# A change to a kernel

A Trainium2 kernel in raw Bass. Each change is traced through the code before it is run; then its result is given, and at the end why.

## The inputs

From the reference program:

~~~python
D_MODEL = 1024
BATCH = 1
SEQ = 512
DEPTH = 2
HEAD_DIM = 64
A_GROUPS = ((128, 1), (512, 4), (2048, 16))
A_HEADS_PER_GROUP = 4
A_N_GROUPS = len(A_GROUPS)
A_WIDTH = A_N_GROUPS * A_HEADS_PER_GROUP * HEAD_DIM
A_OUT = A_HEADS_PER_GROUP * HEAD_DIM
BLK = 128
B_CHUNK = 128
B_GROUPS = 4
B_WIDTH = 512
B_GROUP_DIM = B_WIDTH // B_GROUPS
C_WINDOWS = (2, 4, 8, 16)
C_GROUPS = len(C_WINDOWS)
C_WIDTH = 512
C_GROUP_DIM = C_WIDTH // C_GROUPS
N_BRANCH = 3
D_FF = 2816
EPS = 1e-6
Q_OFF = 0
K_OFF = Q_OFF + A_WIDTH
V_OFF = K_OFF + A_WIDTH
UB_OFF = V_OFF + A_WIDTH
VB_OFF = UB_OFF + B_WIDTH
C_OFF = VB_OFF + B_WIDTH
G_OFF = C_OFF + C_WIDTH
IN_WIDTH = G_OFF + N_BRANCH * D_MODEL
kernel_name = "hybrid_dilated_gmlp_pool_macaron"
_drawn_inputs = setup_inputs
def setup_inputs(seed: int = 0) -> dict:
    key = jax.random.key(seed)
    ks = jax.random.split(key, 32)
    f32 = jnp.float32
    nrm = lambda k, shape, fan_in: jax.random.normal(k, shape, f32) * (fan_in ** -0.5)
    gain = lambda k, shape: 1.0 + 0.05 * jax.random.normal(k, shape, f32)
    small = lambda k, shape: 0.01 * jax.random.normal(k, shape, f32)
    L = DEPTH
    return {
        "x": jax.random.normal(ks[0], (BATCH, SEQ, D_MODEL), f32),
        "ffn1_norm": gain(ks[1], (L, D_MODEL)),
        "ffn1_w_gate": nrm(ks[2], (L, D_MODEL, D_FF), D_MODEL),
        "ffn1_w_up": nrm(ks[3], (L, D_MODEL, D_FF), D_MODEL),
        "ffn1_w_down": nrm(ks[4], (L, D_FF, D_MODEL), D_FF),
        "mix_norm": gain(ks[5], (L, D_MODEL)),
        "w_in": nrm(ks[6], (L, D_MODEL, IN_WIDTH), D_MODEL),
        "b_gate": small(ks[7], (L, N_BRANCH * D_MODEL)),
        "b_ln_g": gain(ks[8], (L, B_WIDTH)),
        "b_ln_b": small(ks[9], (L, B_WIDTH)),
        "b_w_s": nrm(ks[10], (L, B_GROUPS, B_CHUNK, B_CHUNK), B_CHUNK),
        "b_b_s": gain(ks[11], (L, B_GROUPS, B_CHUNK)),
        "c_w": nrm(ks[12], (L, C_GROUPS, C_GROUP_DIM, C_GROUP_DIM), C_GROUP_DIM),
        "c_scale": gain(ks[13], (L, C_GROUPS, C_GROUP_DIM)),
        "w_proj_a": nrm(ks[14], (L, A_OUT, D_MODEL), A_OUT),
        "w_proj_b": nrm(ks[15], (L, B_WIDTH, D_MODEL), B_WIDTH),
        "w_proj_c": nrm(ks[16], (L, C_WIDTH, D_MODEL), C_WIDTH),
        "w_out": nrm(ks[17], (L, D_MODEL, D_MODEL), D_MODEL),
        "ffn2_norm": gain(ks[18], (L, D_MODEL)),
        "ffn2_w_gate": nrm(ks[19], (L, D_MODEL, D_FF), D_MODEL),
        "ffn2_w_up": nrm(ks[20], (L, D_MODEL, D_FF), D_MODEL),
        "ffn2_w_down": nrm(ks[21], (L, D_FF, D_MODEL), D_FF),
        "final_norm": gain(ks[22], (D_MODEL,)),
    }
def setup_inputs(seed=0):
    import zlib
    import numpy as np
    out = dict(_drawn_inputs(seed))
    spreads = {}
    factors = {'b_gate': 8.0,
     'b_ln_g': 4.196,
     'b_ln_b': 31.628,
     'b_b_s': 2.793,
     'c_scale': 2.969,
     'ffn2_norm': 3.483}
    for name, (base, spread) in spreads.items():
        noise = np.random.default_rng([zlib.crc32(name.encode()), seed]).standard_normal(out[name].shape)
        drawn = base * np.exp(spread * noise) if base else spread * noise
        out[name] = __import__('jax').numpy.asarray(drawn.astype(out[name].dtype))
    for name, factor in factors.items():
        out[name] = (out[name] * factor).astype(out[name].dtype)
    return out
~~~

## The kernel

This version passes the check below. Parts that the changes do not touch are left out, as marked.

~~~python
from contextlib import ExitStack, contextmanager
import concourse.bass as bass
from concourse import mybir
F32 = mybir.dt.float32
F32R = mybir.dt.float32r
BF16 = mybir.dt.bfloat16
I32 = mybir.dt.int32
ALU = mybir.AluOpType
ACT = mybir.ActivationFunctionType
P = 128
EPS = 1e-6
HEAD_DIM = 64
HEADS = 4
GROUPS = 3
WINDOW0 = 128
RES = 4
# ... lines 17 to 22 left out
class Count:
    def __init__(self, start=0):
        self.base, self.local, self.outer = start, 0, []
    def next(self, n=1):
        self.local += n
        return self.base + self.local
    def now(self, more=0):
        return self.base + (self.local + more)
# ... lines 31 to 46 left out
def trunk(nc, x, ffn1_norm, ffn1_w_gate, ffn1_w_up, ffn1_w_down, mix_norm, w_in, b_gate, b_ln_g,
# ... lines 48 to 63 left out
    ATT = HEADS * RES
    PAIRS = ATT // 2
    NEAR = 3 * P
    HQ = P // 2
    KEYS = NEAR + 2 * P
# ... lines 69 to 72 left out
    HALF = x.shape[1] // 2
    KH = KD // 2
# ... lines 75 to 80 left out
    with ExitStack() as ctx:
# ... lines 82 to 95 left out
        masks = at("masks", 110 * KB_, RES * KEYS, BF16)
        ident = at("ident", 116 * KB_, P)
        ones = at("ones", 116 * KB_ + 512, P)
        ones_r = at("ones_r", 115 * KB_, P, F32R)
        acc_hi = at("acc_hi", 178 * KB_, S, F32R)
# ... lines 101 to 103 left out
        M = 118 * KB_
        act_hi = at("act_hi", M, UNIT_K * S, F32R)
        act_lo = at("act_lo", M + 16 * KB_, UNIT_K * S, F32R)
        s_hi = at("s_hi", M + 32 * KB_, 7 * KH * HALF, F32R)
# ... lines 108 to 148 left out
        p_tile = [at(f"p_tile{s}", M + 36 * KB_ + s * 3 * KB_, KEYS) for s in range(2)]
        pT = [at("pT0", M + 42 * KB_, KEYS), at("pT1", M + 85 * KB_, KEYS)]
# ... lines 151 to 179 left out
        psum = [ctx.enter_context(nc.psum_tensor(f"psum{s}", [P, 2 * S], F32)) for s in range(2)]
        side = [ctx.enter_context(nc.psum_tensor(f"side{s}", [P, 2 * S], F32)) for s in range(2)]
        def sem(name):
            return ctx.enter_context(nc.semaphore(name))
# ... lines 184 to 206 left out
        side_evacuated = [sem(f"side_evacuated{s}") for s in range(2)]
# ... lines 208 to 236 left out
        pT_written = sem("pT_written")
        pT_made = sem("pT_made")
        head_done = sem("head_done")
        ya_hi_made = sem("ya_hi_made")
        head_made = sem("head_made")
        y_ready = sem("y_ready")
        gate_made = sem("gate_made")
        merged_made = sem("merged_made")
        merged_hi_made = sem("merged_hi_made")
        merged_ready = sem("merged_ready")
        dve_step = sem("dve_step")
        turned = sem("turned")
        out_made = [sem(f"out_made_{e}") for e in ("dve", "act")]
        loaded7 = [sem(f"loaded7_{i}") for i in range(3)]
        t_made = sem("t_made")
        p1_copied = sem("p1_copied")
        part_made = sem("part_made")
        product_done = sem("product_done")
        s_made = sem("s_made")
        s_hi_made = sem("s_hi_made")
# ... lines 257 to 264 stand in the diff
        SUMS_AT = D - P
        OUT_BANKS = (0, 2, 0, 1)
        def index7(n):
            return n - PART_AT[1 if n < PART_AT[2] else 2]
        def buffers7(n, s0):
            i = index7(n)
            return ((raw7, raw[1 - s0], raw[s0])[i % 3], (raw7_lo, raw_lo[1 - s0], raw_lo[s0])[i % 3],
                    t7_sum[s0][i % 3], t7_lo[s0][i % 3], (hi7_0, hi7_1[s0])[i % 2])
        def home_d(d, w):
            return w, w_hi[w] if d else hi_d, w_lo[w]
        def blocks(t):
            return t[:, :].rearrange("p (h k c n) -> p h k c n", h=2, k=KH, c=2)
        def tile7(t, at_col):
            return t[:, at_col:at_col + Q].rearrange("p (k n) -> p k n", n=P)
# ... lines 279 to 281 left out
        def _(sp):
# ... lines 283 to 290 left out
            for vec in (ffn1_norm, final_norm, mix_norm, ffn2_norm, b_gate, c_scale):
                if len(vec.shape) == 1:
                    src = vec.rearrange("(k p) -> k p", p=P)
                elif len(vec.shape) == 2:
# ... lines 295 to 317 left out
            def load_ffn(layer, w_gate, w_up, w_down, opened):
                s0 = 1 - load.slot if opened else load.slot
                g0 = counts["split_made"].now() - opened
# ... lines 321 to 395 left out
        def _(pool):
            def fill(t, c):
                nc.gpsimd.memset(t, c).then_inc(consts_made, 1)
            fill(ident[:, :], 0.0)
            fill(ones[:, :], 1.0)
            pool.wait_ge(consts_made, 2)
            nc.gpsimd.affine_select(out=ident[:, :], in_=ident[:, :], compare_op=ALU.not_equal, fill=1.0,
# ... lines 403 to 405 left out
            nc.gpsimd.memset(masks[:, NEAR + P:KEYS], MASKED).then_inc(mask_step, 1)
            n = 1
            for d in range(0, P, RES):
                m2 = masks[:, NEAR + P:KEYS]
# ... lines 410 to 414 left out
            for r in range(1, RES):
                nc.gpsimd.tensor_copy(masks[:, r * KEYS + NEAR + P:(r + 1) * KEYS], masks[:, NEAR + P:KEYS]).then_inc(mask_step, 1)
                n += 1
            for r in range(RES):
                near = masks[:, r * KEYS + P:r * KEYS + NEAR]
# ... lines 420 to 424 left out
                ends = masks[:, r * KEYS:r * KEYS + P]
# ... lines 426 to 430 left out
                m1 = masks[:, r * KEYS + NEAR:r * KEYS + NEAR + P]
# ... lines 432 to 435 left out
            for layer in range(DEPTH):
                pool.wait_ge(side_evacuated[1], 5 + layer * 4 + (2 * layer + 1) * (PART_PAIRS[2][1] - PART_PAIRS[1][0]))
# ... lines 438 to 440 left out
        def _(pe):
            counts = {k: Count() for k in ("ev0", "ev1", "sv0", "sv1", "h", "acc", "act", "w_sT", "pool_split",
                                           "vb", "p", "pT", "head", "y", "merged", "unit7", "s", "acc_split")}
            counts["unit"] = Count(2)
            pe_slot = [0]
            def begin(s):
                pe.wait_ge(evacuated[s], counts[f"ev{s}"].next())
                return psum[s]
            def begin_side(s):
                pe.wait_ge(side_evacuated[s], counts[f"sv{s}"].next())
                return side[s]
# ... lines 452 to 485 left out
            def norm_sums(by_token):
                pe.wait_ge(acc_ready, counts["acc"].next(1 + KD))
                o = begin_side(0)
                pe.wait_ge(acc_split, counts["acc_split"].next())
                nc.tensor.matmul(o[:, 0:S], ones_r[:, :], acc_hi[:, :], start=True, stop=False)
# ... lines 491 to 502 left out
            def product(o, col, x, w_h, w_l):
                for k in range(KH):
                    b = slice((x * KH + k) * HALF, (x * KH + k + 1) * HALF)
                    for n, (l, r) in enumerate(((w_h, s_hi), (w_h, s_lo), (w_l, s_hi))):
# ... lines 507 to 509 left out
            def unit7(n, s0):
                s = n % 2
                o, o2 = begin(s), begin_side(s)
                _, w_lo_, _, t, hi = buffers7(n, s0)
                m = counts["unit7"].now()
# ... lines 515 to 532 left out
            def ffn(opening):
# ... lines 534 to 537 left out
                for n in range(2, 2 * PART_PAIRS[0][1]):
                    o = begin_side(1) if opening and n == 2 else begin(n % 2)
# ... lines 540 to 558 left out
            def turn_in(d, o):
                pe.wait_ge(x_loaded[d], 16)
                for c in range(2):
                    for t in range(TILES):
                        a = d * (2 * S) + t * UNIT_N + c * P
                        mm = nc.tensor.transpose(o[:, c * S + t * P:c * S + (t + 1) * P], x_in[:, a:a + P], ident[:, :])
                mm.then_inc(turned, 1)
            def keep_running(n):
                for _ in range(n):
                    nc.tensor.transpose(psum[0][:, S:S + P], ident[:, :], ident[:, :])
            keep_running(14)
            turn_in(0, begin_side(0))
            pe.wait_ge(gains_loaded, 16)
            nc.tensor.transpose(psum[0][:, 0:GAINS], vectors[0:GAINS, :], ident[0:GAINS, 0:GAINS]).then_inc(vectors_turned, 1)
            keep_running(10)
            turn_in(1, begin_side(1))
# ... lines 575 to 577 left out
            for q in range(D_PAIRS):
                if q == 1:
                    turn_in(2, begin(1))
                elif q == 2:
                    turn_in(3, begin_side(0))
# ... lines 583 to 596 left out
            nc.tensor.transpose(begin_side(1)[:, 0:N_VEC], vectors[0:N_VEC, :], ident[0:N_VEC, 0:N_VEC]).then_inc(vectors_turned, 1)
            for layer in range(DEPTH):
# ... lines 599 to 602 left out
                pe.wait_ge(head_made, counts["head"].now(1))
                pe.wait_ge(params_loaded, 16 * 5 + layer * (16 * 5))
                o = begin_side(1)
                for g in range(KB):
                    mm = nc.tensor.transpose(o[:, g * P:(g + 1) * P], w_s[:, g * P:(g + 1) * P], ident[:, :])
# ... lines 608 to 610 left out
                def pool_out(s):
                    pe.wait_ge(pool_split, counts["pool_split"].next())
                    o = begin_side(s)
# ... lines 614 to 639 left out
                def mix_chunks(s):
                    o = begin_side(s)
# ... lines 642 to 648 left out
                def turn_values(u):
                    pe.wait_ge(evacuated[u % 2], counts[f"ev{u % 2}"].now(1))
                    o = begin_side(V_SIDES[u])
                    for r in range(RES):
                        for c in range(2):
                            mm = nc.tensor.transpose(o[:, r * UNIT_N + c * P:r * UNIT_N + (c + 1) * P],
                                                     vT[u][:, c * S + r * P:c * S + (r + 1) * P], ident[:, :])
# ... lines 656 to 675 left out
                counts["ev0"].next(PHASE // (3 * KD) - 1)
                stream = dict(at=0, w=None)
                def project_to(end):
                    for q in range(stream["at"], end):
                        h, k, n = q // (3 * KD), q // 3 % KD, q % 3
                        c = h % 2
                        if q % (3 * KD) == 0:
                            pe.wait_ge(evacuated[0], free + max(h - 1, 0))
                            if c == 0:
                                stream["w"] = unit()
                        whi, wlo = stream["w"]
                        l, r = ((whi, h_hi), (whi, h_lo), (wlo, h_hi))[n]
                        mm = nc.tensor.matmul(psum[0][:, c * S:(c + 1) * S], l[:, k * UNIT_N + c * P:k * UNIT_N + (c + 1) * P],
                                              r[:, k * S:(k + 1) * S], start=(k == 0 and n == 0), stop=(k == KD - 1 and n == 2))
                        if k == KD - 1 and n == 2:
                            mm.then_inc(half_done if c == 0 else unit_done, 1)
                    stream["at"] = end
                def score_pair(n):
                    jp, r = divmod(n, RES)
                    t = qk[jp]
                    outs = (begin_side(0), begin(1))
                    if n == RES:
                        pe.wait_ge(evacuated[0], free + 6)
                    q, k = r * P, GROUPS * S
                    for h, k0, k1, col in ((0, 0, NEAR, 0), (1, P, NEAR, P), (1, NEAR, S, 0)):
                        for b in range(2):
                            nc.tensor.matmul(outs[b][h * HQ:(h + 1) * HQ, col:col + k1 - k0],
                                             t[rows_of(b), q + h * HQ:q + (h + 1) * HQ], t[rows_of(b), k + k0:k + k1],
                                             start=True, stop=True)
                    for g in range(1, GROUPS):
                        q, k = g * S + r * P, (GROUPS + g) * S + r * P
                        col = NEAR + (g - 1) * P
                        for h in range(2):
                            for b in range(2):
                                mm = nc.tensor.matmul(outs[b][h * HQ:(h + 1) * HQ, col:col + P],
                                                      t[rows_of(b), q + h * HQ:q + (h + 1) * HQ], t[rows_of(b), k:k + P],
                                                      start=True, stop=True)
                                if g == GROUPS - 1 and h == 1:
                                    mm.then_inc((side_done[0], scored_b)[b], 1)
                def turn_pair(n):
                    pe.wait_ge(p_made, counts["p"].next())
                    if n == 0:
                        pe.wait_ge(side_evacuated[1], counts["sv1"].now(1))
                    for c in range(KEYS // P):
# ... lines 720 to 733 stand in the diff
                    for m, (g, t, c0, q0, q1) in enumerate(parts):
                        for b in range(2):
                            col = t * A_WIDTH + g * A_OUT + (2 * jp + b) * HEAD_DIM
                            mm = nc.tensor.matmul(side[1][rows_of(b), KEYS + q0:KEYS + q1], v[:, col:col + HEAD_DIM],
# ... lines 738 to 752 stand in the diff
                        pe.wait_ge(head_made, counts["head"].now(1))
                    columns(begin(0), unit(), ya_hi, ya_lo, range(KA), True, True).then_inc(unit_done, 1)
                    columns(begin(1), unit(), yc_hi, yc_lo, range(KB), True, True).then_inc(unit_done, 1)
                pe.wait_ge(y_ready, counts["y"].next(2))
                project(True)
                with rounds(pe, D_PAIRS - 1, counts, unit=6, ev0=3, ev1=3):
                    for s in (0, 1, 0):
                        columns(begin(s), unit(), h_hi, h_lo, range(KD), True, True).then_inc(unit_done, 1)
                    project()
                counts["merged"].next(D_PAIRS)
                def need_merged(k):
                    if k % 2 == 0:
                        pe.wait_ge(merged_ready, counts["merged"].now(k // 2 + 1 - D_PAIRS))
                for s in OUT_BANKS:
                    o = begin(s) if s < 2 else begin_side(0)
# ... lines 768 to 772 left out
            def turn(t, k0, k1):
                o = (side + psum)[t]
                for k in range(k0, k1):
                    mm = nc.tensor.transpose(o[:, k * P:(k + 1) * P], xT[:, k * S + t * P:k * S + (t + 1) * P], ident[:, :])
                return mm
            pe.wait_ge(h_ready, counts["h"].next(D_PAIRS - 1))
            for t in range(TILES):
                begin_side(t) if t < 2 else begin(t - 2)
                turn(t, 0, KD - 2)
            pe.wait_ge(acc_ready, counts["acc"].next(1 + KD))
            token_sums(psum[1], SUMS_AT).then_inc(sums_made, 1)
# ... lines 784 to 789 left out
        def _(act):
            counts = {k: Count(1) for k in ("ev0", "ev1", "se0", "se1")}
            counts |= {k: Count() for k in ("unit", "raw0", "raw1", "act", "sd0", "sd1", "ln", "yb", "neg",
                                            "pT_written", "head", "merged", "unit7", "l0", "l1", "l2", "t", "s")}
            slot = [0]
            def split(k=UNIT_K, n=UNIT_N, parts=1, home=None, before=0):
# ... lines 796 to 798 left out
                act.wait_ge(unit_done, counts["unit"].now(2 - before))
                nc.scalar.activation((home[0] if home else w_hi[s])[:, 0:k * n], raw[s][:, 0:k * n], ACT.Copy).then_inc(hi_made, 1)
            def taken(s):
                if s < 2:
                    act.wait_ge(evacuated[s], counts[f"ev{s}"].next())
                else:
                    act.wait_ge(side_evacuated[s - 2], counts[f"se{s - 2}"].next())
            norms = [0]
            def sum_hi():
                norms[0] += 1
                act.wait_ge(acc_ready, norms[0] * (1 + KD))
                nc.scalar.activation(acc_hi[:, :], acc[:, :], ACT.Copy).then_inc(acc_hi_made, 1)
            def input_hi(gain, d):
                for c in range(2):
                    a = bass.ds(d * (2 * S) + c * S, S)
                    mm = nc.scalar.activation(h_hi[:, a], xT[:, a], ACT.Copy,
# ... lines 815 to 833 left out
            def root(cols=None):
                counts["sd0"].next()
                act.wait_ge(side_evacuated[0], counts["se0"].next())
# ... lines 837 to 843 left out
            def ffn(layer, gain, last):
                g0 = counts["unit"].now()
                opening = layer == 0 and not last
                s0 = 1 - slot[0] if last else slot[0]
                def sums_hi(made, which):
                    act.wait_ge(s_made, counts["s"].now(made))
                    for q in which:
                        a = slice(q * KH * HALF, (q + 1) * KH * HALF)
                        nc.scalar.activation(s_hi[:, a], s_sum[:, a], ACT.Copy).then_inc(s_hi_made, 1)
                def silu():
                    nc.scalar.activation(gs[:, :], gs[:, :], ACT.Silu).then_inc(silu_made, 1)
                def inner(i):
# ... lines 856 to 865 left out
                    if opening and i == 1:
                        act.wait_ge(side_evacuated[1], counts["se1"].next())
# ... lines 868 to 875 left out
                def inner_hi(i):
                    act.wait_ge(act_made, counts["act"].next())
                    nc.scalar.activation(pair(act_hi, i), us[:, :], ACT.Copy).then_inc(act_hi_made, 1)
                def done(n):
                    act.wait_ge(unit_done, g0 + n + 3)
                def hi(dst, src):
                    nc.scalar.activation(dst, src, ACT.Copy).then_inc(hi_made, 1)
# ... lines 883 to 896 left out
                def up_hi(i):
# ... lines 898 to 900 left out
                    nc.scalar.activation(pair(act_hi, i), us[:, :], ACT.Copy).then_inc(act_hi_made, 1)
                def split_d(k, d):
                    r, w, _ = home_d(d, slot[0])
                    slot[0] = 1 - slot[0]
                    if d == 1:
                        act.wait_ge(loaded7[0], counts["l0"].next(16))
                    else:
                        act.wait_ge(raw_loaded[r], counts[f"raw{r}"].next(16))
                    act.wait_ge(unit_done, counts["unit"].now(2))
# ... lines 910 to 914 left out
                for b, (p0, p1) in enumerate(PART_PAIRS):
                    n0, k = PART_AT[b], 2 * (p1 - p0)
                    if b > 0:
                        for n in range(n0, n0 + k):
                            m = counts["unit7"].now()
# ... lines 920 to 924 left out
                            elif n % 2:
                                counts["ev0"].next()
                                act.wait_ge(side_evacuated[0], counts["se0"].next())
# ... lines 928 to 931 left out
                            nc.scalar.activation(p1_copy, side[n % 2][:, S:S + HALF], ACT.Copy).then_inc(p1_copied, 1)
# ... lines 933 to 946 left out
                    for d in range(D_PAIRS):
# ... lines 948 to 952 left out
                        elif not final:
# ... lines 954 to 956 left out
                        elif not last or layer < DEPTH - 1:
# ... lines 958 to 961 left out
                        elif last and layer == DEPTH - 1:
# ... lines 963 to 973 left out
            nc.scalar.activation(ones_r[:, :], ones[:, :], ACT.Copy)
            def first_weights(q):
                a = slice(q * 2 * UNIT_N, (q + 1) * 2 * UNIT_N)
                act.wait_ge(first_loaded[q], 16)
                nc.scalar.activation(w_hi[0][:, a], raw[0][:, a], ACT.Copy).then_inc(first_hi, 1)
            first_weights(0)
            act.wait_ge(vectors_turned, 1)
            nc.scalar.activation(table[:, 0:GAINS], psum[0][:, 0:GAINS], ACT.Copy).then_inc(table_made, 1)
            act.wait_ge(table_made, 1)
            X_IN = (side[0], side[1], psum[1], side[0])
            def first_input(d, c):
                if c == 0:
                    act.wait_ge(turned, d + 1)
                nc.scalar.activation(h_hi[:, (2 * d + c) * S:(2 * d + c + 1) * S], X_IN[d][:, c * S:(c + 1) * S], ACT.Copy,
                                     scale=table[:, T_FFN1 + 2 * d + c:T_FFN1 + 2 * d + c + 1]).then_inc(first_h_hi, 1)
            def keep(d, taken_):
                act.wait_ge(first_h, 2 * d + 2)
                nc.scalar.activation(pair(xT, d), X_IN[d][:, :], ACT.Copy).then_inc(taken_, 1)
# ... lines 992 to 1005 left out
            keep(1, side_evacuated[1])
            keep(3, side_evacuated[0])
# ... lines 1008 to 1011 left out
            nc.scalar.activation(table[:, GAINS:N_VEC], side[1][:, GAINS:N_VEC], ACT.Copy).then_inc(side_evacuated[1], 1)
            act.wait_ge(side_evacuated[1], counts["se1"].next())
            for layer in range(DEPTH):
# ... lines 1015 to 1024 left out
                nc.scalar.activation(cw_hi[:, :], cw[:, :], ACT.Copy).then_inc(cw_hi_made, 1)
# ... lines 1026 to 1028 left out
                nc.scalar.activation(w_sT[:, :], side[1][:, 0:KB * P], ACT.Copy).then_inc(side_evacuated[1], 1)
                step()
                counts["ev1"].next()
                def pool_sums_hi(s):
                    act.wait_ge(pooled, layer * 4 + 2 * s + 2)
                    nc.scalar.activation(c_hi[:, 2 * s * S:2 * (s + 1) * S].rearrange("p (c s) -> p c s", s=S),
                                         c_pad[:, 2 * s * CP:2 * (s + 1) * CP].rearrange("p (c s) -> p c s", s=CP)[:, :, PAD:CP],
                                         ACT.Copy).then_inc(pool_hi_made, 1)
                def pool_hi(s):
                    act.wait_ge(side_done[s], counts[f"sd{s}"].next())
                    if s == 0:
                        counts["se0"].next()
                    for c in range(2):
                        g = 2 * s + c
                        mm = nc.scalar.activation(yc_hi[:, g * S:(g + 1) * S], side[s][:, c * S:(c + 1) * S], ACT.Copy,
# ... lines 1044 to 1049 left out
                for u in range(2):
                    act.wait_ge(evacuated[u], counts[f"ev{u}"].next())
                    nc.scalar.activation(pair(ub, u), pair(ub, u), ACT.Gelu).then_inc(gelu_made, 1)
                    pool_hi(u)
# ... lines 1054 to 1056 left out
                for u in range(2):
                    if u == 0:
                        step(home=third_home, before=1)
                    act.wait_ge(unit_done, counts["unit"].now(1 + u))
                    for t in range(2 * u, 2 * u + 2):
                        mm = nc.scalar.activation(vb[:, t * BW:(t + 1) * BW], psum[u][:, (t % 2) * BW:(t % 2 + 1) * BW], ACT.Gelu,
# ... lines 1063 to 1065 left out
                def gating_hi(s):
                    act.wait_ge(yb_made, counts["yb"].next())
                    nc.scalar.activation(pair(yb_hi, s), gs[:, :], ACT.Copy).then_inc(yb_hi_made, 1)
                act.wait_ge(ln_var_made, counts["ln"].next())
                nc.scalar.activation(ln_rs, ln_rs, ACT.Sqrt).then_inc(ln_std_made, 1)
                def take_values(u):
                    s = V_SIDES[u]
                    act.wait_ge(side_done[s], counts[f"sd{s}"].next())
                    nc.scalar.activation(
                        v[:, :].rearrange("p (r n) -> p r n", r=RES)[:, :, u * UNIT_N:(u + 1) * UNIT_N],
                        side[s][:, :].rearrange("p (r n) -> p r n", r=RES), ACT.Copy).then_inc(side_evacuated[s], 1)
                    if s == 0:
                        counts["se0"].next()
                for u in range(GROUPS):
                    step(parts=1 if u < GROUPS - 1 else 2)
                    counts[f"ev{u % 2}"].next()
                take_values(0)
                counts["sd0"].next()
                counts["se0"].next()
                gating_hi(0)
                step(parts=2)
                counts["ev1"].next()
                take_values(1)
                gating_hi(1)
                step(n=P)
                counts["ev0"].next()
                take_values(2)
                step(n=P)
# ... lines 1094 to 1100 stand in the diff
                    act.wait_ge(head_done, counts["head"].next(2))
                    dst = ya_hi[:, jp * S:(jp + 1) * S].rearrange("p (i r) -> p r i", r=RES)[:, r, :]
                    nc.scalar.activation(dst, side[1][:, KEYS:KEYS + P], ACT.Copy).then_inc(ya_hi_made, 1)
                def sigmoids(g, s, col):
                    act.wait_ge(evacuated[s], counts[f"ev{s}"].next())
                    for c in range(2):
                        mm = nc.scalar.activation(gate[g][:, c * S:(c + 1) * S], gate[g][:, c * S:(c + 1) * S], ACT.Sigmoid,
                                                  bias=table[:, bass.ds(col + (g * KD + c), 1)])
                    mm.then_inc(gate_made, 1)
                def exponential(b):
                    act.wait_ge(neg_max_made, counts["neg"].next())
                    nc.scalar.activation(p_tile[b][:, :], p_tile[b][:, :], ACT.Exp, bias=neg_max[:, b:b + 1],
                                         accum_out=row_sum[:, b:b + 1]).then_inc(exp_made, 1)
                def take_turned():
# ... lines 1115 to 1143 stand in the diff
                    step(KA)
                    sigmoids(2, 0, col)
                    step(KB)
                    step()
                    counts["ev1"].next(2)
                    counts["ev0"].next()
                    act.wait_ge(merged_made, counts["merged"].next())
                    nc.scalar.activation(pair(m_hi, d), gate[0][:, :], ACT.Copy).then_inc(merged_hi_made, 1)
                project(0, bias_col)
                with rounds(act, D_PAIRS - 1, counts, unit=6, raw0=48, raw1=48, ev0=3, ev1=3, merged=1) as i:
                    col = bias_col + i * 2 + 2
                    for g in range(3):
                        step(KB if g == 2 else UNIT_K)
                        if g < 2:
# ... lines 1158 to 1161 left out
                    residual(layer * KD + T_FFN2, d, s)
                ffn(layer, layer * KD + (T_FFN1 + KD), True)
            act.wait_ge(evacuated[1], counts["ev1"].next())
            nc.scalar.activation(norm_cols, norm_cols, ACT.Sqrt).then_inc(std_made, 1)
            act.wait_ge(rstd_made, 1 + 3 * DEPTH)
            for n, (t, c0, c1) in enumerate(OUT_ACT):
                act.wait_ge(turned, D_PAIRS + t + 1)
                nc.scalar.activation(x_out[:, t * D + c0:t * D + c1], (side + psum)[t][:, c0:c1], ACT.Copy,
                                     scale=norm_cols[:, t:t + 1]).then_inc(out_made[1], 1)
                act.wait_ge(out_made[1], n + 1)
                act.dma_start(out[0, t * P:(t + 1) * P, c0:c1], x_out[:, t * D + c0:t * D + c1]).then_inc(stored, 16)
        @block.vector
        def _(dve):
# ... lines 1175 to 1181 stand in the diff
                ins.then_inc(side_evacuated[s], 1)
                return counts[f"se{s}"].next()
            def chain(ins):
                ins.then_inc(dve_step, 1)
                dve.wait_ge(dve_step, counts["step"].next())
            def split(k=UNIT_K, n=UNIT_N, home=None):
                s = slot[0]
                slot[0] = 1 - s
                dve.wait_ge(hi_made, counts["hi"].next())
                a = slice(0, k * n)
                hi, lo = home or (w_hi[s], w_lo[s])
                nc.vector.tensor_tensor(lo[:, a], raw[s][:, a], hi[:, a].bitcast(F32), ALU.subtract).then_inc(split_made, 1)
            def step(k=UNIT_K, n=UNIT_N):
# ... lines 1195 to 1204 left out
            def scaled(dst, s):
                return nc.vector.tensor_tensor(dst, two(psum[s][:, :]), rstd2, ALU.mult)
# ... lines 1207 to 1212 left out
            def sum_lo():
                dve.wait_ge(acc_hi_made, counts["acc_hi"].next())
                nc.vector.tensor_tensor(acc_lo[:, :], acc[:, :], acc_hi[:, :].bitcast(F32), ALU.subtract).then_inc(acc_split, 1)
            def last_residual(scale, d, s):
                if d == D_PAIRS - 1:
                    for c in range(2):
# ... lines 1219 to 1222 left out
                        x_, src = xT[:, (2 * d + c) * S:(2 * d + c + 1) * S], psum[s][:, c * S:(c + 1) * S]
# ... lines 1224 to 1227 left out
                    for c in range(2):
                        dve.wait_ge(sq_made, counts["sq"].next())
                        dve.wait_ge(acc_ready, counts["acc"].now())
# ... lines 1231 to 1239 left out
            def take(scale, d, s):
                x_, src = pair(xT, d), (psum + side)[s][:, :]
# ... lines 1242 to 1248 left out
                else:
                    v_ = side_out(s - 2, i_)
                    dve.wait_ge(side_evacuated[s - 2], v_)
# ... lines 1252 to 1258 left out
            def add_squares(sq):
                dve.wait_ge(sq_made, counts["sq"].next())
                for c in range(2):
                    dve.wait_ge(acc_ready, counts["acc"].now())
# ... lines 1263 to 1267 left out
            def inverse_root(by_token):
                dve.wait_ge(side_done[0], counts["side0"].next())
                if by_token:
                    nc.vector.tensor_scalar(norm_cols, side[0][:, S:S + TILES], 1.0 / D, EPS, ALU.mult, ALU.add)
                side_out(0, nc.vector.tensor_scalar(rstd[:, :], side[0][:, 0:S], 1.0 / D, EPS, ALU.mult, ALU.add))
# ... lines 1273 to 1277 left out
            def ffn(layer, own, gain, last):
                g0 = counts["unit"].now()
# ... lines 1280 to 1297 left out
                def sums_lo(which):
                    for q in which:
                        dve.wait_ge(s_hi_made, counts["s_hi"].next())
                        a = slice(q * KH * HALF, (q + 1) * KH * HALF)
                        i_ = nc.vector.tensor_tensor(s_lo[:, a], s_sum[:, a], s_hi[:, a].bitcast(F32), ALU.subtract)
                    return i_
                def while_up(i):
                    if i == 1:
                        normalise_input(range(KH))
                    elif i == 2:
# ... lines 1308 to 1317 left out
                def inner(i):
# ... lines 1319 to 1327 left out
                    if opening and i == 1:
                        side_out(1, nc.vector.tensor_tensor(two(gs[:, :]), two(side[1][:, :]), rstd2, ALU.mult))
# ... lines 1330 to 1372 left out
                def split_d(k, d):
# ... lines 1374 to 1379 left out
                    if d == 1:
                        counts["l0"].next(16)
# ... lines 1382 to 1385 left out
                def unit7(b, n, n0, k, pending):
                    s = n % 2
                    m = counts["unit7"].now()
# ... lines 1389 to 1396 left out
                    chain(nc.vector.tensor_tensor(wide[:, :].rearrange("p (q t) -> p q t", t=HALF)[:, 0:3 + 4 * s:2 + 4 * s, :],
                                                  two_halves(psum[s][:, 0:S]), twice(p1_copy), ALU.add))
# ... lines 1399 to 1401 left out
                    chain(nc.vector.tensor_tensor(two_halves(u34[:, :]), two_halves(psum[s][:, S:2 * S]), twice(u2), ALU.add))
                    evac(s, nc.vector.tensor_tensor(dst[:, 3 * HALF:], psum[s][:, 3 * HALF:], u34[:, 0:HALF], ALU.add))
# ... lines 1404 to 1408 left out
                    v_ = side_out(s, nc.vector.tensor_tensor(dst[:, HALF:3 * HALF], side[s][:, 0:S], u34[:, :], ALU.add))
                    if s == 1:
                        dve.wait_ge(side_evacuated[1], v_)
# ... lines 1412 to 1415 left out
                for b, (p0, p1) in enumerate(PART_PAIRS):
# ... lines 1417 to 1426 left out
                    for d in range(D_PAIRS):
# ... lines 1428 to 1430 left out
                        elif not final:
                            lo_first(n0 + k + D_PAIRS)
                            lo_rest(n0 + k + D_PAIRS)
                        elif not last or layer < DEPTH - 1:
# ... lines 1435 to 1439 left out
                        elif b == 0 and d == 1:
                            sums_lo(HI_ORDER[2:5])
                        elif b == 0 and d == 2:
# ... lines 1443 to 1449 left out
                        elif last and layer == DEPTH - 1:
# ... lines 1451 to 1457 left out
            for s_, n in ((evacuated[0], 1), (evacuated[1], 1), (side_evacuated[0], 1), (side_evacuated[1], 1),
                          (split_made, 2), (unit_done, 2), (head_made, 1)):
# ... lines 1460 to 1464 left out
            X_IN = (side[0], side[1], psum[1], side[0])
# ... lines 1466 to 1479 left out
            side_out(0, nc.vector.tensor_copy(pair(xT, 0), side[0][:, :]))
# ... lines 1481 to 1491 left out
            counts["se0"].next()
# ... lines 1493 to 1503 left out
            for layer in range(DEPTH):
# ... lines 1505 to 1519 left out
                def pool_sums_lo(s):
                    dve.wait_ge(pool_hi_made, counts["pool_hi"].next())
# ... lines 1522 to 1526 left out
                def yc_lo_part(s):
                    dve.wait_ge(yc_hi_made, counts["yc_hi"].next())
                    for c in range(2):
                        g = 2 * s + c
                        i_ = nc.vector.scalar_tensor_tensor(yc_lo[:, g * S:(g + 1) * S], side[s][:, c * S:(c + 1) * S],
# ... lines 1532 to 1553 left out
                for u in range(2):
# ... lines 1555 to 1565 left out
                    counts[f"side{u}"].next()
# ... lines 1567 to 1570 left out
                for u in range(2):
                    dve.wait_ge(evacuated[u], counts[f"ev{u}"].now())
# ... lines 1573 to 1593 left out
                def gating(s):
                    dve.wait_ge(side_done[s], counts[f"side{s}"].next())
# ... lines 1596 to 1598 left out
                    v_ = side_out(s, nc.vector.tensor_tensor(
                        g4, side[s][:, :].rearrange("p (g b t) -> p g b t", g=2, t=CHUNK),
                        bias_s[:, 2 * s * CHUNK:2 * (s + 1) * CHUNK].rearrange("p (g t) -> p g t", t=CHUNK)
                        .unsqueeze(2).broadcast_to([P, 2, TILES, CHUNK]), ALU.add))
                    dve.wait_ge(side_evacuated[s], v_)
# ... lines 1604 to 1609 left out
                def take_values(u):
# ... lines 1611 to 1613 left out
                    for c in range(2):
                        i_ = nc.vector.tensor_tensor(
                            vT[u][:, c * S:(c + 1) * S].rearrange("p (r i) -> p i r", r=RES),
                            psum[u % 2][:, c * S:(c + 1) * S].rearrange("p (i r) -> p i r", r=RES), rstd_i, ALU.mult)
                    evac(u % 2, i_)
                for u in range(GROUPS):
                    if u > 0:
                        split()
                    if u == 2:
                        gating(0)
                        counts["side0"].next(2)
                        counts["se0"].next(2)
# ... lines 1626 to 1629 left out
                def take_qk(jp, chunk, s, c):
                    if chunk == GROUPS:
                        return nc.vector.tensor_tensor(qk[jp][:, chunk * S:(chunk + 1) * S], psum[s][:, c * S:(c + 1) * S],
                                                       rstd[:, :], ALU.mult)
                    d_ = qk[jp][:, chunk * S:(chunk + 1) * S].rearrange("p (r i) -> p i r", r=RES)
                    s_ = psum[s][:, c * S:(c + 1) * S].rearrange("p (i r) -> p i r", r=RES)
# ... lines 1636 to 1648 left out
                def head_lo(n):
                    jp, r = divmod(n, RES)
                    dve.wait_ge(ya_hi_made, counts["head"].next())
                    a = slice(jp * S, (jp + 1) * S)
                    nc.vector.tensor_tensor(ya_lo[:, a].rearrange("p (i r) -> p r i", r=RES)[:, r, :],
                                            side[1][:, KEYS:KEYS + P],
                                            ya_hi[:, a].rearrange("p (i r) -> p r i", r=RES)[:, r, :].bitcast(F32),
                                            ALU.subtract).then_inc(head_made, 1)
                def masked_max(n, b, scored):
                    r = n % RES
                    return nc.vector.tensor_tensor_reduce(
                        p_tile[b][:, :], scored[:, 0:KEYS], masks[:, r * KEYS:(r + 1) * KEYS],
                        1.0, 3 * MASKED, ALU.add, ALU.max, row_max[:, b:b + 1])
                def negate(b):
                    nc.vector.tensor_scalar(neg_max[:, b:b + 1], row_max[:, b:b + 1], -1.0, None,
# ... lines 1664 to 1674 stand in the diff
                    dve.wait_ge(evacuated[1], v_)
                    negate(1)
                def normalise(b):
                    dve.wait_ge(exp_made, counts["exp"].next())
                    chain(nc.vector.reciprocal(row_inv[:, b:b + 1], row_sum[:, b:b + 1]))
                    nc.vector.tensor_scalar(p_tile[b][:, :], p_tile[b][:, :], row_inv[:, b:b + 1], None,
                                            ALU.mult).then_inc(p_made, 1)
                def take_gate(g, s):
                    evac(s, scaled(two(gate[g][:, :]), s))
                dve.wait_ge(mask_step, MASK_STEPS)
                def take_half(h):
                    m, c = divmod(h, 2)
                    if c == 0:
                        dve.wait_ge(half_done, counts["half"].next())
                    else:
                        done()
                    if m < 3:
                        evac(0, take_qk(1, QK_UNITS[m][c], 0, c))
                    else:
                        evac(0, nc.vector.tensor_tensor(gate[m - 3][:, c * S:(c + 1) * S], psum[0][:, c * S:(c + 1) * S],
# ... lines 1695 to 1702 stand in the diff
                        take_half((0, 2, 3, 5)[n])
# ... lines 1704 to 1718 stand in the diff
                    dve.wait_ge(gate_made, counts["gate"].next(2))
                    evac(1, nc.vector.tensor_tensor(gate[1][:, :], gate[1][:, :], psum[1][:, :], ALU.mult))
                    step(KB)
                    v_ = evac(0, nc.vector.tensor_tensor(gate[0][:, :], gate[0][:, :], psum[0][:, :], ALU.mult))
                    split()
                    dve.wait_ge(evacuated[0], v_)
                    chain(nc.vector.tensor_tensor(gate[0][:, :], gate[0][:, :], gate[1][:, :], ALU.add))
                    done()
                    dve.wait_ge(gate_made, counts["gate"].next())
                    v_ = evac(1, nc.vector.tensor_tensor(gate[2][:, :], gate[2][:, :], psum[1][:, :], ALU.mult))
                    dve.wait_ge(evacuated[1], v_)
                    nc.vector.tensor_tensor(gate[0][:, :], gate[0][:, :], gate[2][:, :], ALU.add).then_inc(merged_made, 1)
                    dve.wait_ge(merged_hi_made, counts["merged"].next())
# ... lines 1732 to 1734 left out
                with rounds(dve, D_PAIRS - 1, counts, unit=6, hi=6, ev0=3, ev1=3, step=1, gate=3, merged=1) as i:
                    for g in range(3):
                        step(KB if g == 2 else UNIT_K)
                        if g == 0:
                            dve.wait_ge(merged_ready, counts["merged"].now())
# ... lines 1740 to 1747 left out
            evac(1, nc.vector.tensor_scalar(norm_cols[:, 0:TILES], psum[1][:, SUMS_AT:SUMS_AT + TILES], 1.0 / D, EPS, ALU.mult, ALU.add))
# ... lines 1749 to 1751 left out
            for t, c0, c1 in OUT_DVE:
                dve.wait_ge(turned, D_PAIRS + t + 1)
                nc.vector.tensor_scalar(x_out[:, t * D + c0:t * D + c1], (side + psum)[t][:, c0:c1], norm_cols[:, t:t + 1],
# ... lines 1755 to 1769 left out
    shape = inputs["x"].shape
# ... lines 1771 to 1774 left out
~~~

## The check

Each version is built for the chip and then run in the instruction-level simulator with its race detector on. The run must end, and the outputs must be finite and agree with the reference within bounds. A version can fail by a data race, a semaphore race, a deadlock, NaN or inf, wrong values, a read of memory that it has not written, or a refusal by the build. The simulator fills memory that was never written with NaN and refuses most reads of bytes that still belong to an earlier tile.

## Change 1, to the kernel above

~~~diff
--- before.py
+++ after.py
@@ -257,8 +257,8 @@
         s_ready = sem("s_ready")
         block = ctx.enter_context(nc.Block())
         PHASE = 6 * 2 * 3 * KD
-        SCORES_AT = (10, 48, 86, 124, 162, 194, 226, 258)
-        TURNS_AT = (38, 76, 114, 152, 185, 217, 249, 281)
+        GROUPS_AT = (10, 48, 82, 120, 162, 190, 216, 244, 270, PHASE)
+        TURNED_B = KEYS
         MASK_STEPS = 1 + P // RES + (RES - 1) + 6 * RES
         OUT_DVE = ((0, 0, D // 2), (0, D // 2, D), (2, 0, D), (3, 0, D // 2))
         OUT_ACT = ((1, 0, D // 2), (1, D // 2, D), (3, D // 2, D))
@@ -720,14 +720,13 @@
                         mm = nc.tensor.transpose(side[1][:, c * P:(c + 1) * P], p_tile[0][:, c * P:(c + 1) * P], ident[:, :])
                     mm.then_inc(pT_written, 1)
                     pe.wait_ge(p_made, counts["p"].next())
-                    o = begin_side(0)
                     for c in range(KEYS // P):
-                        mm = nc.tensor.transpose(o[:, c * P:(c + 1) * P], p_tile[1][:, c * P:(c + 1) * P], ident[:, :])
+                        o, at_ = (side[0], TURNED_B + c * P) if c < 3 else (psum[1], TURNED_B + (c - 3) * P)
+                        mm = nc.tensor.transpose(o[:, at_:at_ + P], p_tile[1][:, c * P:(c + 1) * P], ident[:, :])
                     mm.then_inc(pT_written, 1)
                 def value_pair(n):
                     jp, r = divmod(n, RES)
-                    pe.wait_ge(pT_made, counts["pT"].next())
-                    pe.wait_ge(side_evacuated[0], counts["sv0"].now(1 if n == PAIRS - 1 else 0))
+                    pe.wait_ge(pT_made, counts["pT"].next(2))
                     pe.wait_ge(head_made, counts["head"].next())
                     parts = ((0, 1, P, 0, P), (0, 2, 2 * P, 0, P), (0, 0, 0, 0, HQ), (0, 3, HQ, HQ, P),
                              (1, r, NEAR, 0, P), (2, r, NEAR + P, 0, P))
@@ -738,15 +737,14 @@
                                                   pT[b][:, c0:c0 + q1 - q0], start=(m == 0), stop=(m == len(parts) - 1))
                             if m == len(parts) - 1:
                                 mm.then_inc(head_done, 1)
-                for n in range(PAIRS):
-                    project_to(SCORES_AT[n])
-                    score_pair(n)
-                    if n > 0:
-                        value_pair(n - 1)
-                    project_to(TURNS_AT[n])
-                    turn_pair(n)
-                project_to(PHASE)
-                value_pair(PAIRS - 1)
+                for n in range(PAIRS + 2):
+                    project_to(GROUPS_AT[n])
+                    if n > 1:
+                        value_pair(n - 2)
+                    if n < PAIRS:
+                        score_pair(n)
+                    if 0 < n <= PAIRS:
+                        turn_pair(n - 1)
                 def project(last_head=False):
                     columns(begin(1), unit(), yb_hi, yb_lo, range(KB), True, True).then_inc(unit_done, 1)
                     if last_head:
@@ -1094,7 +1092,7 @@
                 step(parts=2)
                 counts["ev1"].next()
                 counts["sd0"].next(PAIRS)
-                counts["se0"].next(ATT)
+                counts["se0"].next(PAIRS)
                 counts["sd1"].next()
                 def head_hi(n):
                     jp, r = divmod(n, RES)
@@ -1115,29 +1113,33 @@
                     act.wait_ge(pT_written, counts["pT_written"].next())
                     nc.scalar.activation(pT[0][:, :], side[1][:, 0:KEYS], ACT.Copy).then_inc(pT_made, 1)
                     act.wait_ge(pT_written, counts["pT_written"].next())
-                    nc.scalar.activation(pT[1][:, :], side[0][:, 0:KEYS], ACT.Copy).then_inc(side_evacuated[0], 1)
+                    nc.scalar.activation(pT[1][:, 0:3 * P], side[0][:, TURNED_B:TURNED_B + 3 * P], ACT.Copy)
+                    nc.scalar.activation(pT[1][:, 3 * P:KEYS], psum[1][:, TURNED_B:TURNED_B + 2 * P], ACT.Copy).then_inc(pT_made, 1)
                 bias_col = T_BGATE + layer * (3 * KD)
                 counts["ev0"].next(6)
                 counts["ev1"].next(PAIRS)
                 for n in range(PAIRS):
                     if n == 0:
                         step(parts=2)
-                    if n > 0:
-                        head_hi(n - 1)
+                    if n > 1:
+                        head_hi(n - 2)
                     if n == 1:
                         step(parts=2)
                     if n == 5:
                         step()
+                    if n > 0:
+                        take_turned()
                     for b in range(2):
                         exponential(b)
                     if n in (2, 3):
                         step()
                     if n == 6:
                         step(KB)
-                    take_turned()
                     if n in (5, 6):
                         counts["ev0"].next()
                         sigmoids(n - 5, 0, bias_col)
+                head_hi(PAIRS - 2)
+                take_turned()
                 head_hi(PAIRS - 1)
                 counts["ev0"].next()
                 def project(d, col):
@@ -1175,7 +1177,7 @@
             counts = {k: Count() for k in ("unit", "hi", "step", "h_hi", "sq", "acc", "side0", "side1", "std", "rstd",
                                            "silu", "act_hi", "gelu", "ln_std", "yc_hi", "yb_hi", "exp",
                                            "head", "gate", "merged", "pooled", "y", "half", "scored_b", "unit7",
-                                           "l0", "l1", "l2", "s_hi", "t", "acc_hi", "pool_hi")}
+                                           "l0", "l1", "l2", "s_hi", "t", "acc_hi", "pool_hi", "pT_written")}
             counts |= {k: Count(1) for k in ("ev0", "ev1", "se0", "se1")}
             slot = [0]
             def side_out(s, ins):
@@ -1664,11 +1666,14 @@
                                             ALU.mult).then_inc(neg_max_made, 1)
                 def score_max(n):
                     dve.wait_ge(side_done[0], counts["side0"].next())
+                    if n > 0:
+                        dve.wait_ge(pT_written, counts["pT_written"].next())
                     nc.vector.memset(small[:, 126:127], 0.0)
                     v_ = side_out(0, masked_max(n, 0, side[0]))
                     dve.wait_ge(side_evacuated[0], v_)
                     negate(0)
-                    counts["se0"].next()
+                    if n > 0:
+                        dve.wait_ge(pT_written, counts["pT_written"].next())
                     dve.wait_ge(scored_b, counts["scored_b"].next())
                     nc.vector.memset(small[:, 126:127], 0.0)
                     v_ = evac(1, masked_max(n, 1, psum[1]))
@@ -1695,8 +1700,8 @@
                                                         rstd[:, :], ALU.mult))
                 for n in range(PAIRS):
                     score_max(n)
-                    if n > 0:
-                        head_lo(n - 1)
+                    if n > 1:
+                        head_lo(n - 2)
                     normalise(0)
                     normalise(1)
                     if n < 4:
@@ -1704,15 +1709,20 @@
                         split()
                         if n in (0, 2):
                             take_half((1, None, 4)[n])
-                    elif n in (4, 7):
-                        take_half(6 if n == 4 else 10)
-                        take_half(7 if n == 4 else 11)
+                    elif n == 4:
+                        take_half(6)
+                        take_half(7)
+                    elif n == 7:
+                        take_half(10)
                     elif n == 5:
                         split()
                         take_half(8)
                     else:
                         take_half(9)
                         split(KB)
+                counts["pT_written"].next(2)
+                head_lo(PAIRS - 2)
+                take_half(11)
                 head_lo(PAIRS - 1)
                 def project(d):
                     step(KA)
~~~

### Trace

**Step 1. The hunks in order.**
- Constants: `GROUPS_AT` has ten stops and replaces `SCORES_AT`/`TURNS_AT`. `TURNED_B = KEYS` = 640.
- `turn_pair`: the p_tile[1] transposes move to `side[0]` columns 640:1024 and `psum[1]` columns 640:896, and `begin_side(0)` goes.
- `value_pair`: `pT_made` is counted by 2, and the `side_evacuated[0]` wait goes.
- PE loop: value(n-2), score(n), turn(n-1), over ten trips.
- ACT: `se0` advances by 8 instead of 16. pT[1] is filled by two activations, the second incrementing `pT_made`. `head_hi` and `take_turned` shift later.
- DVE: there is a new count `pT_written` with two waits per `score_max` for n > 0. `se0.next()` goes, `head_lo` is delayed, and half 11 is taken after `head_lo(6)`.

**Step 2. Counts.**
Per layer `pT_written` rises by 16. ACT consumes 2×8. DVE consumes 7×2 plus `counts["pT_written"].next(2)`, which is 16.
`pT_made` rises by 16, and PE consumes 8×2.
`side_evacuated[0]` now rises once per pair, through `side_out(0, masked_max(...))`, so 8. PE calls `begin_side(0)` 8 times and ACT advances by `PAIRS` = 8. `side_evacuated[1]`, which the pool wait uses, is untouched. The counts agree.

**Step 3. Does the projection stream deadlock?**
With KD = 8 a half is 24 matmuls and PHASE is 288. Half h starts at 24h and needs halves 0..h-2 taken.
- Trip 0 stops at 10. Trip 1 reaches 48, so halves 0 and 1 finish, and DVE trip 0 takes both.
- Trip 2 reaches 82: half 2 is done, and half 3 (start 72) needs halves 0 and 1 taken. DVE trip 1 takes half 2.
- Trip 3 reaches 120: halves 3 and 4 finish for DVE trip 2. Trip 4 reaches 162: half 5 finishes for DVE trip 3, as `free + 6` in `score_pair(4)` needs.
- Trip 5 stops at 190, inside half 7. DVE trip 4 waits for half 7, and ACT's `step()` at n == 5 may wait for the same unit. PE still gets through value(3), score(5) and turn(4), whose inputs come from DVE work before `take_half(6)`. Trip 6 starts with `project_to(216)`, passes 192 and frees both. Half 8 needs halves 0..6 taken, which holds.
- Trip 7 reaches 244, finishing half 9 for DVE trip 6. Trip 8 reaches 270, finishing half 10. Trip 9 reaches 288, finishing half 11, which DVE takes after `head_lo(6)`. That head comes from value(6) in trip 8.

No cycle appears. The body of `step` is partly left out, so its exact waits rest on the printed `split`.

**Step 4. Are the p_tile and pT buffers reused too early?**
`masked_max(n, 0)` overwrites p_tile[0] after `pT_written` 2n-1, the completion of its transposes. `masked_max(n, 1)` overwrites p_tile[1] after 2n.
ACT rewrites pT in `take_turned` only after `head_hi(n-2)` has waited on `head_done`, when value(n-2) has read it. The last pair follows `head_hi(PAIRS - 2)`. In bytes, both are ordered.

**Step 5. Are the new PSUM columns reused safely in bytes?**
Both tensors are 1024 fp32 wide. Columns 640:1024 and 640:896 are in bounds and disjoint from the scores in 0:640. turn(n) rewrites them one trip after turn(n-1), behind value(n-1)'s `counts["pT"].next(2)`, which covers ACT's reads. The fp32 transposes may clear written-bits in that bank, but every score matmul is `start=True, stop=True`, so no open sum is lost. The values in `side[1]` finish before the next turn on the PE queue. Bytes are sound.

**Step 6. Are they safe by bank?**
A 4 KiB tensor is two banks, columns 0:512 and 512:1024. Scores occupy 0:640, so 512:640 (group 2) shares the second bank with `TURNED_B` = 640 onward. The Trainium skill's PSUM page says that two engines may not be in one bank and quadrant at once, even at disjoint columns or as two reads.

Trip n = 1: PE finishes score(1), then turn(0). It writes `side[1]` and raises `pT_written` to 1. Its next wait, on `p_made` for b = 1, was met by DVE's `normalise(1)` in trip 0, before DVE reached `score_max(1)`. PE goes straight on to `o, at_ = (side[0], TURNED_B + c * P)`, writing columns 640:1024 of `side[0]`.

DVE in `score_max(1)` waits `side_done[0]`, then `pT_written` ≥ 1, then reads `scored[:, 0:KEYS]` of `side[0]`. The wait that covers the `side[0]` transposes, `pT_written` ≥ 2, comes after `negate(0)`. The same semaphore value releases DVE's read and precedes PE's write, and nothing orders the two. They touch the same bank on all 128 partitions. A middle trip, n = 4, repeats it with 7 and 8; n = 7 with 13 and 14.

**Step 7. Do other pairs share a bank?**
After `pT_written` = 2, ACT reads `psum[1][:, TURNED_B:...]` while DVE may run `masked_max(1, 1)` over `psum[1][:, 0:640]`. That is two engines in the second bank of `psum[1]`.
On `side[1]`, trip 2: value(0) writes columns 640:768, and ACT's `head_hi(0)` and DVE's `head_lo(0)` read them. PE's turn(1) transposes into 0:640, and its `p_made` came from DVE trip 1, before `head_lo(0)` of trip 2. Before the change, turn(n) waited on a `p_made` that followed `head_lo(n-1)` in the DVE queue. That protection is gone, so PE can write 512:640 while ACT reads 640:768.

**Step 8. Remaining edges.**
pT[1]'s first activation has no increment of its own. The second follows it on the same strict-FIFO ScalarE queue and carries the increment. The operands are fp32 reads of PSUM by ACT and DVE and fp32 transposes by PE, all legal. `score_pair(n+1)` writes the second bank of `side[0]` after `pT_made` for n-1 and after `side_evacuated[0]`, so that direction is ordered.

**Step 9. Weighing.**
Counts, progress and byte lifetimes close. What stays open is bank sharing, met first in `side[0]` at pair 1, where PE's transposes and DVE's masked maximum are released at almost the same moment. The forecast is a PSUM bank conflict, reported as a race. The doubt is whether the detector compares banks or only bytes; by bytes alone this version would pass.

Verdict before the run: it fails with a data race (chance of passing: 42 in 100).

### Result

The version failed with a data race.

~~~text
PsumBankConflict: PSUM bank conflict (core 0): DVE READ(side0) and the earlier PE WRITE(side0) both use PSUM bank 5, partitions 0-31, and nothing orders them: the earlier instruction is PE instruction #2949 and engine DVE is only synchronized with PE instructions through #2946.
Prior Instruction I-4034 :  PE Matmult out=[dt.float32@side0_set+896:[[1024, 128], [1, 128]]] in=[dt.float32@ident_62_set:[[128, 128], [1, 128]], dt.float32@p_tile1_124_set+256:[[640, 128], [1, 128]]] start_tensor_calc=True stop_tensor_calc=True is_transpose=True tile_size=(128, 128) tile_position=(0, 0) 
Current Instruction I-16838 : DVE TENSOR_TENSOR_REDUCE_ADD_MAX out=[dt.float32@p_tile0_123_set:[[640, 128], [1, 640]], dt.float32@small_68_set+46:[[128, 128], [1, 1]]] in=[dt.float32@side0_set:[[1024, 128], [1, 640]], dt.bfloat16@masks_61_set+640:[[2560, 128], [1, 640]], -3000000000000000300000000000000, 1] isa_opcode=174 verify=True op_name=TENSOR_TENSOR_REDUCE_ADD_MAX rd1_en=True subdim=0 shape=CustomDveShape.TTSS imm2=0.0 row=1 perf_max=0 stateful=False 
~~~

## Trying a fix

Step 6 found this: PE #2949 is `turn_pair`'s write at side0 column 896, bank 5; DVE, synchronized through #2946, reads side0 columns 0:640. DVE must await ACT's copies through `pT_made`. Step 7's `side[1]` sharing needs `head_made` before `turn_pair`, hence `head_lo` before `score_max`.

~~~diff
--- before.py
+++ after.py
@@ -714,4 +714,5 @@
                                     mm.then_inc((side_done[0], scored_b)[b], 1)
                 def turn_pair(n):
+                    pe.wait_ge(head_made, counts["head"].now(1))
                     pe.wait_ge(p_made, counts["p"].next())
                     if n == 0:
@@ -1178,5 +1179,5 @@
                                            "silu", "act_hi", "gelu", "ln_std", "yc_hi", "yb_hi", "exp",
                                            "head", "gate", "merged", "pooled", "y", "half", "scored_b", "unit7",
-                                           "l0", "l1", "l2", "s_hi", "t", "acc_hi", "pool_hi", "pT_written")}
+                                           "l0", "l1", "l2", "s_hi", "t", "acc_hi", "pool_hi", "pT_made")}
             counts |= {k: Count(1) for k in ("ev0", "ev1", "se0", "se1")}
             slot = [0]
@@ -1668,11 +1669,9 @@
                     dve.wait_ge(side_done[0], counts["side0"].next())
                     if n > 0:
-                        dve.wait_ge(pT_written, counts["pT_written"].next())
+                        dve.wait_ge(pT_made, counts["pT_made"].next(2))
                     nc.vector.memset(small[:, 126:127], 0.0)
                     v_ = side_out(0, masked_max(n, 0, side[0]))
                     dve.wait_ge(side_evacuated[0], v_)
                     negate(0)
-                    if n > 0:
-                        dve.wait_ge(pT_written, counts["pT_written"].next())
                     dve.wait_ge(scored_b, counts["scored_b"].next())
                     nc.vector.memset(small[:, 126:127], 0.0)
@@ -1700,7 +1699,7 @@
                                                         rstd[:, :], ALU.mult))
                 for n in range(PAIRS):
-                    score_max(n)
                     if n > 1:
                         head_lo(n - 2)
+                    score_max(n)
                     normalise(0)
                     normalise(1)
@@ -1721,5 +1720,5 @@
                         take_half(9)
                         split(KB)
-                counts["pT_written"].next(2)
+                counts["pT_made"].next(2)
                 head_lo(PAIRS - 2)
                 take_half(11)
~~~

ACT's second `pT_made` follows both PE transposes and all its copies, so one DVE wait covers banks in `side[0]` and `psum[1]`; `head_made` covers `side[1]`. DVE counts 7×2+2 = 16 per layer, matching ACT. The new risk is a cycle: `head_lo(n-2)` needs `value_pair(n-2)`, which precedes `turn_pair(n-1)`, and the required halves were taken in earlier trips. Left-out `step` waits keep some doubt. Chance of passing: 85 in 100.

The patched version deadlocked.

~~~text
DeadlockException: Deadlock detected!
simulate(): machine quiescent with 20 timeline(s) still parked — deadlock:
  core 0 I-14487: parked on SemWait { wait: SyncWait { sync_type: semaphore, id: 125, ant_name: Some("unit_done"), wait_mode: sem_ge_imm, wait_value: Some(53), wait_reg: None }, receive_overhead_ns: 8 }
  core 0 I-14489: parked on DeviceAcquire { device: Engine { engine: Activation, component: WAIT_STAGE }, role: OTHER, parts: DeviceParts { mask: 65535, mode: 0 } }
  core 0 I-14491: parked on DeviceAcquire { device: Engine { engine: Activation, component: WAIT_STAGE }, role: OTHER, parts: DeviceParts { mask: 65535, mode: 0 } }
  core 0 I-14492: parked on DeviceAcquire { device: Engine { engine: Activation, component: WAIT_STAGE }, role: OTHER, parts: DeviceParts { mask: 65535, mode: 0 } }
[cut]
~~~

### A second try, on top of the first

The bank fault no longer shows; the first patch fell short by adding an edge that closes a cycle. The printed part parks ACT on `unit_done` ≥ 53, likely the fourth streamed unit awaited by `step()` at n = 5; the rest is cut. In trip 5 PE stops at 190. `turn_pair(4)` now waits for `head_lo(3)`, which follows DVE trip 4 and its `take_half(7)`. That half ends only at 8×24 = 192, two matmuls later, in PE trip 6. Before the patch PE passed that turn. The repair must finish half 7 before the turn. Raising stop 190 to 192 keeps the group order and both bank waits. Checking every other stop: DVE trips 0 to 3 need 48, 72, 120, 144; trips 5 to 7 need 216, 240, 264, all within the next stop.

~~~diff
--- before.py
+++ after.py
@@ -258,5 +258,5 @@
         block = ctx.enter_context(nc.Block())
         PHASE = 6 * 2 * 3 * KD
-        GROUPS_AT = (10, 48, 82, 120, 162, 190, 216, 244, 270, PHASE)
+        GROUPS_AT = (10, 48, 82, 120, 162, 192, 216, 244, 270, PHASE)
         TURNED_B = KEYS
         MASK_STEPS = 1 + P // RES + (RES - 1) + 6 * RES
~~~

At 192 the stream completes half 7 without starting half 8, so it needs only halves 0 to 5 taken, which DVE trip 3 supplies. DVE then leaves trip 4, ACT's fifth-trip step can proceed, and `head_lo(3)` releases PE. Counts stay unchanged. The remaining risk is a left-out wait in `step` or a later bank overlap that the deadlock hid. Chance of passing: 86 in 100.

The patched version passed the check.

The run confirms that the twice-patched version ends and passes; it was not run on a chip. It cures the fault with real ordering; `head_made` and the stop at 192 were not tested alone. It gives up PE's turn overlapping the maximum on `side[0]` and `head_lo`. "The required halves were taken in earlier trips" was false: half 7 was not finished. The `step()` reading guessed at left-out lines. Delaying `take_half(7)` past `head_lo(3)` would be another way to break this cycle; it was not run.

## Why change 1 failed

The deciding rule is on the Trainium skill's PSUM page: two engines may not use one bank and 32-partition quadrant at once, even in disjoint columns. On trn2 it measured a TensorE write with a VectorE read there raising `PSUM_COLLISION` and giving wrong data.

Before the change, PE ran `o = begin_side(0)` ahead of the second set of transposes, so they followed DVE's evacuation of `side[0]`.

The second fault has its own rule: a wait on another engine's increment also waits for every wait that stands ahead of that increment in that engine's queue.

The trace in hindsight. The forecast was right, and by the right cause: step 6 decided it, with the pair and bank that the message bears out.

The result settles step 9's doubt: the detector compares banks.

Step 3 matters again for the repair. It let PE pass `turn_pair(4)` before half 7 because that turn then needed only DVE work from before `take_half(6)`. The added `head_made` wait removed that slack, and the first patched run deadlocked.

Step 7's two further conflicts were not run separately. The patched version orders both: the `pT_made` wait puts ACT's `psum[1]` read before DVE's, and the `head_made` wait in `turn_pair`, with `head_lo` ahead of `score_max`, puts the `side[1]` reads before the next transposes.

To carry over. When a change moves PSUM results to free columns so that engines can overlap, divide every access into 512-column fp32 banks and check that a wait orders, one way or the other, every two accesses of different engines to one bank and 32-partition quadrant, two reads included. Check also that the count in that wait is reached only after the last of the accesses it must cover. When a repair adds such a wait, trace again everything queued ahead of the increment that it needs.
